# A change to a kernel

A Trainium2 kernel in Tile. Each change is traced through the code before it is run; then its result is given, and at the end why.

## The inputs

From the reference program:

~~~python
D_MODEL = 1024
BATCH = 1
SEQ = 128
DEPTH = 1
DEC_BATCH = 1
DEC_SEQ = 512
PAST_LEN = 128
GRID_W = 64
D_A = 512
NH_A = 4
DH_A = D_A // NH_A
CHUNK = 128
D_B = 512
CONV_W = 31
D_FF = 2816
FFN_CONV = 3
N_MOD = 6
SPLIT_SIZES = (D_A, D_A, D_A, D_A, NH_A, NH_A, NH_A, NH_A, 2 * D_B, D_MODEL, D_MODEL)
IN_COLS = 4 * D_A + 4 * NH_A + 2 * D_B + 2 * D_MODEL
FORGET_BIAS = 3.0
EPS = 1e-6
kernel_name = "hybrid_mlstm_conformer_dit_step"
_first_inputs = setup_inputs
_narrow_inputs = setup_inputs
~~~

The reference program's inputs, by name, type and shape:

~~~text
x_prompt: float32 [1, 128, 1024]
x_sample: float32 [1, 512, 1024]
c: float32 [1, 1024]
state_C: float32 [1, 1, 2, 4, 128, 128]
state_n: float32 [1, 1, 2, 4, 128]
state_m: float32 [1, 1, 2, 4]
c_ctx: float32 [1024]
w_ada: float32 [1, 1024, 6144]
b_ada: float32 [1, 6144]
norm1_g: float32 [1, 1024]
w_in: float32 [1, 1024, 5136]
b_in: float32 [1, 5136]
mlstm_norm_g: float32 [1, 512]
w_proj_a: float32 [1, 512, 1024]
conv_dw_w: float32 [1, 31, 512]
conv_dw_b: float32 [1, 512]
conv_ln_g: float32 [1, 512]
conv_ln_b: float32 [1, 512]
w_proj_b: float32 [1, 512, 1024]
w_out: float32 [1, 1024, 1024]
norm2_g: float32 [1, 1024]
w_up: float32 [1, 1024, 5632]
ffn_dw_w: float32 [1, 3, 3, 2816]
ffn_dw_b: float32 [1, 2816]
w_down: float32 [1, 2816, 1024]
final_norm_g: float32 [1024]
~~~

## The kernel

This version passes the check below. Parts that the changes do not touch are left out, as marked.

~~~python
from contextlib import ExitStack
import numpy as np
import concourse.bass as bass
import concourse.tile as tile
from concourse import mybir
from concourse._compat import with_exitstack
F32 = mybir.dt.float32
F32R = mybir.dt.float32r
BF16 = mybir.dt.bfloat16
AF = mybir.ActivationFunctionType
ALU = mybir.AluOpType
P = 128
D = 1024
KD = D // P
NCTX = 128
NLAT = 512
T = NCTX + NLAT
TH = T // 2
NH = 4
NCH = T // P
CONV_W = 31
PADW = 15
TF = 656
D_FF = 2816
NF = D_FF // P
NFH = NF // 2
GRID_W = 64
ROWP = GRID_W + 1
NROW = NLAT // GRID_W
GF = NCTX + 1 + NROW * ROWP
EPS = 1e-6
QS = float(P) ** -0.5
BIG = 1e30
_COLS = {}
_n = 0
for _name, _w in [("c", 16), ("b_ada", 48), ("norm1_g", 8), ("b_q", 4), ("b_k", 4), ("b_o", 4), ("b_gi", 1),
                  ("b_gf", 1), ("b_ua", 4), ("b_ub", 4), ("b_ga", 8), ("b_gb", 8), ("mlstm_g", 4),
                  ("conv_b", 4), ("ln_g", 4), ("ln_b", 4), ("conv_w", 4 * CONV_W), ("norm2_g", 8),
                  ("ffn_b", NF), ("ffn_w", NF * 9), ("final_g", 8), ("m0", 1)]:
    _COLS[_name] = (_n, _n + _w)
    _n += _w
NCOLS = _n
NSEL = 128 + 128 + 4 + 8 + 8
NMASK = 2 * 128
ROUNDS = [list(range(6 * r, 6 * r + 6)) for r in range(3)]
LASTF = list(range(18, NF))
UPS = [list(range(0, 7)), list(range(7, 13)), list(range(13, 19)), list(range(19, NF))]
NPR = 3
FORMS = ["A11", "S1", "S2", "A12", "S3", "S4", "A22"]
READS = [("S1", "S3", "A22"), ("A11", "S2", "A12", "S3", "S4")]
FW_ = NPR * P
NA = 38
NA2 = 21
NAD = 4
HOLE = 600.0
NB = 15
NC2 = 11
SLACK = 450.0
ROOM = 400.0
COLD = 0.0
TL = 384
SLACK_FFN = -1000.0
MARGIN = 0.0
NFST = 256
NAD1 = 6
NST = 3
NWT = 3
FIRST = [("u", 0), ("u", 4), ("g", 0), ("k", 0)]
ORDER = [("u", 0), ("g", 0), ("k", 0), ("q", 0), ("k", 1), ("q", 1), ("u", 1), ("v", 0), ("u", 2), ("u", 3),
         ("k", 2), ("q", 2), ("k", 3), ("q", 3), ("v", 1), ("o", 0), ("o", 1), ("o", 2), ("o", 3)]
BRANCH = [(w[0], int(w[1])) for w in
          "g0 g1 a0 a1 g2 a2 g3 a3 b0 b1 g4 a4 b2 g5 a5 b3 g6 a6 b4 g7 a7 b5 b6 b7".split()]
def _blocks():
    b = []
    held = {0: 2, 1: 3}
    for k in range(KD):
        b += [(nm, k, m) for nm, m in FIRST]
    for nm, m in ORDER:
        if nm == "v":
            held[len(b) // GB] = len(b) // GB + NWT
            held[len(b) // GB + 1] = 0
            b += [("v", k, 2 * m + i) for k in range(KD) for i in range(2)]
# ... lines 83 to 86 left out
    for nm, m in BRANCH:
# ... lines 88 to 94 left out
    for nm in ("upA", "upB"):
# ... lines 96 to 98 left out
    for i, fs in enumerate(UPS):
# ... lines 100 to 102 left out
        if i < len(ROUNDS):
            ev, od_ = ROUNDS[i][0::2], ROUNDS[i][1::2]
            for q in range(4):
                pairs[len(b) // GB] = (i, q)
                for m in (2 * q + 1, 2 * q):
                    n = [("dn", k, m) for k in ev] + [("dn", k, m) for k in od_]
                    b += n + n[:GB - len(n)]
        else:
            for nm, npre in (("dnA", 3), ("dnB", 0)):
                b += [(nm, f, m) for m in range(npre) for f in LASTF[:-1]]
                b += [(nm, LASTF[-1], m) for m in range(npre)]
                b += [(nm, f, m) for m in range(npre, 8) for f in LASTF]
    return b, held, pairs
GB = 8
BLOCKS, HELD, PAIRS = _blocks()
NSTART = 2
NGRP = -(-len(BLOCKS) // GB)
UNITS = []
for _g in range(NGRP):
    if _g in PAIRS:
        UNITS += [("f", _g, _j) for _j in range(len(FORMS))]
    elif _g - 1 not in PAIRS:
        UNITS.append(("c", _g, 0))
UNIT_AT = {_u: _i for _i, _u in enumerate(UNITS)}
class _Timed:
    def __init__(self, eng, order, key):
        self._eng, self._order, self._key = eng, order, key
    def __getattr__(self, name):
        fn = getattr(self._eng, name)
        def call(*args, **kw):
            ops = [a for a in (*args, *kw.values()) if hasattr(a, "tensor")]
            if self._key == "V":
                self._order.before(ops)
            self._order.issue(self._key, name, ops, args, kw)
            return fn(*args, **kw)
        return call
class _Order:
    LAT = 150.0
    SETS = {AF.Sqrt: 0, AF.Exp: 1, AF.Tanh: 1, AF.Ln: 2, AF.Gelu_apprx_tanh: 3}
    def __init__(self):
        self.free = {"Q": 1700.0}
        self.ready = {}
        self.side = []
        self.bg = {}
        self.line = None
        self.filling = False
        self.table = None
        self.hold = False
        self.slack = SLACK
        self.used = {}
        self.rings = {}
        self.avail = {}
    @property
    def now(self):
        return self.free.get("PE", 0.0)
    @staticmethod
    def _size(ap):
        n = 1
        for d in ap.shape[1:]:
            n *= d
        return n
    def cost(self, key, name, ops, args, kw):
        n = self._size(ops[0])
        if key == "PE":
            n = self._size(ops[2])
            if name == "transpose":
                return n / 1.2
            if ops[2].tensor.dtype == F32:
                return n / (2.4 if kw.get("tile_position") is not None else 0.6) + 10
            return n / 2.4 + 3 if n >= 256 or ops[2].tensor.dtype == BF16 else 213.0
        points = sum(57 for a in ops[1:] if self._size(a) == 1 < n)
        if key == "S":
            f = ([a for a in (*args, *kw.values()) if isinstance(a, AF)] or [AF.Copy])[0]
            c = 51 + n / 1.2 + 93 * ("accum_out" in kw) + 45 * (f != AF.Copy) + (48 if points else 0)
            if f in self.SETS and self.SETS[f] != self.table:
                self.table = self.SETS[f]
                c += 1283
            return c
        if key == "V":
            fast = name in ("tensor_scalar", "tensor_copy", "memset")
            if name == "reciprocal":
                return 70 + 6.2 * n
            return 70 + points + n / (1.92 if fast else 0.96)
        if key == "G":
            return 70 + n * 1.1
        return ops[0].shape[0] * n * 4 / 360.0
    def issue(self, key, name, ops, args, kw):
        out, ins = ops[0], ops[1:]
        acc = kw.get("accum_out")
        t = max([self.free.get(key, 0.0)] + [self.ready.get(a.tensor.name, 0.0) for a in ins if a is not acc])
        if key == "Q":
            t = max(t, self.now)
        t = max(t, self.avail.pop(out.tensor.name, 0.0))
        if key in ("V", "S", "G"):
            t = max(t, self.ready.get(out.tensor.name, 0.0) - self.LAT)
        t += self.cost(key, name, ops, args, kw) * (2 if key == "PE" and t < COLD else 1)
        self.free[key] = t
        done = t + (2000.0 if key == "Q" else self.LAT)
        for a in (out,) if acc is None else (out, acc):
            self.ready[a.tensor.name] = done
        for a in ops:
            self.used[a.tensor.name] = max(done, self.used.get(a.tensor.name, 0.0))
        if self.line is not None and key in ("V", "S", "G"):
            self.line[0] = max(self.line[0], done)
    def ring(self, key, tile_, bufs):
        names = self.rings.setdefault(key, [])
        names.append(tile_.tensor.name)
        if len(names) > bufs:
            self.avail[names[-1]] = self.used.get(names[-1 - bufs], 0.0)
        return tile_
    def force(self, t):
        while not t[2]:
            self._go(t)
    def before(self, ops):
        while self.idle_work() and not self.filling:
            t = max(self.ready.get(a.tensor.name, 0.0) for a in ops[1:] or ops)
            if t < self.free.get("V", 0.0) + HOLE:
                break
            self.fill()
    def spawn(self, gen):
        t = [0.0, gen, False]
        self.side.append(t)
        self._go(t)
        return t
    def _go(self, t):
        outer, self.line = self.line, t
        t[0] = self.now
        try:
            wait = next(t[1])
            t[0] = max(t[0] if wait is None else wait, self.now + 50.0)
        except StopIteration:
            t[2] = True
            self.side.remove(t)
        self.line = outer
    def until(self, *tiles):
        while True:
            t = max(self.ready.get(a.tensor.name, 0.0) for a in tiles) + MARGIN
            if t <= self.now:
                return
            yield t
    def room(self, key):
        while self.free.get(key, 0.0) > self.now + ROOM:
            yield self.free[key] - ROOM
    def step(self):
        for t in list(self.side):
            if not t[2] and t[0] <= self.now:
                self._go(t)
        while self.idle_work() and self.free.get("V", 0.0) < self.now + (SLACK if min(self.bg) < 20 else self.slack):
            self.fill()
    def finish_one(self):
        first = min((s for s in self.side if s is not self.line), key=lambda s: s[0])
        self.free["PE"] = max(self.now, first[0])
        self._go(first)
        self.step()
    def finish(self, *tasks):
        for t in tasks:
            while not t[2]:
                self.finish_one()
    def idle_work(self):
        return any(lane < 20 or not self.hold for lane in self.bg)
    def later(self, tag, fn, lane=0):
        self.bg.setdefault(lane, []).append((tag, fn))
    def fill(self):
        outer, self.line = self.line, None
        self.filling = True
        lane = min(self.bg, key=lambda k: k // 10)
        work = self.bg.pop(lane)
        work.pop(0)[1]()
        if work:
            self.bg[lane] = work
        self.line = outer
        self.filling = False
    def waits(self, tag):
        return any(t == tag for work in self.bg.values() for t, _ in work)
    def need(self, tag):
        while self.waits(tag):
            self.fill()
@with_exitstack
def tile_trunk(
# ... lines 282 to 290 left out
    ada2_d: bass.AP,
    w_d: bass.AP,
    cst_d: bass.AP,
    yT: bass.AP,
    ocst: bass.AP,
    om: bass.AP,
):
    nc = tc.nc
    od = _Order()
    V, S, G, PE, Q = (_Timed(e, od, k) for e, k in ((nc.vector, "V"), (nc.scalar, "S"), (nc.gpsimd, "G"),
                                                    (nc.tensor, "PE"), (nc.sync, "Q")))
    cp = ctx.enter_context(tc.tile_pool(name="cp", bufs=1))
    ap = ctx.enter_context(tc.tile_pool(name="ap", bufs=NA))
    sp = ctx.enter_context(tc.tile_pool(name="sp", bufs=NST))
    wp = ctx.enter_context(tc.tile_pool(name="wp", bufs=NWT))
    sm = ctx.enter_context(tc.tile_pool(name="sm", bufs=2))
    pools = {}
    def psum_pools(nmm, nps, banks):
        if pools:
            pools["stack"].close()
        pools["stack"] = st = ExitStack()
        pools["nmm"], pools["nps"], pools["banks"] = nmm, nps, banks
        od.rings.clear()
        pools["mm"] = st.enter_context(tc.tile_pool(name=f"mm{nmm}", bufs=nmm, space=bass.MemoryType.PSUM))
        pools["ps"] = st.enter_context(tc.tile_pool(name=f"ps{nps}", bufs=nps, space=bass.MemoryType.PSUM))
    psum_pools(2, 4, 2)
    ctx.enter_context(tc.manual_schedule())
    first = ExitStack()
    adp = first.enter_context(tc.tile_pool(name="adp", bufs=2 * NAD1))
    def A(shape, dt=F32, name="a"):
        return ap.tile(shape, dt, tag="A", name=name)
    def small(shape, name):
        if shape[1] >= 64:
            return A(shape, name=name)
        return sm.tile(shape, F32, tag=name, name=name)
    def mm_ps():
        if pools["banks"] == 1:
            return mm_bank(), mm_bank()
        return od.ring("mm", pools["mm"].tile([P, 2, 512], F32, tag="mm", name="mm"), pools["nmm"])
    def mm_bank():
        return od.ring("mm", pools["mm"].tile([P, 512], F32, tag="mm", name="mm"), pools["nmm"])
    def bank(pt, h):
        return pt[h][:, 0:TH] if isinstance(pt, tuple) else pt[:, h, 0:TH]
    def ps():
        return od.ring("ps", pools["ps"].tile([P, 512], F32, tag="ps", name="ps"), pools["nps"])
    def halves(t):
        return t[:, 0:T].rearrange("p (h n) -> p h n", h=2)
    HALF = [slice(0, TH), slice(TH, T)]
    cols = cp.tile([P, NCOLS], F32, name="cols")
    sel = cp.tile([P, NSEL], F32, name="sel")
# ... lines 341 to 343 left out
    def col(name, i=0):
        a = _COLS[name][0] + i
        return cols[:, a:a + 1]
    def colr(name):
        a, b = _COLS[name]
        return cols[:, a:b]
    bidx = {b: i for i, b in enumerate(BLOCKS)}
    stage = {}
    ready = {}
    lines = {}
    live = {}
    raws = {}
    def load(g, must=True):
        if g in stage or g in ready or g in raws or g >= NGRP:
            return
        while len(live) >= NST:
            if not must:
                return
            od.force(next(t for t in lines.values() if not t[2]))
        t = od.ring("st", sp.tile([P, GB * P], F32, tag="st", name="wst"), NST)
        n = 2 * FW_ if g in PAIRS or g - 1 in PAIRS else GB * P
        Q.dma_start(t[:, 0:n], w_d[g, :, 0:n])
        stage[g] = t
        live[g] = 1 if n == GB * P else len(READS[g not in PAIRS])
    def prep(g):
        if g in ready or g >= NGRP:
            return
        load(g)
        src = stage.pop(g)
        hi = od.ring("wh", wp.tile([P, GB * P], F32R, tag="wh", name="wh"), NWT)
        lo = od.ring("wl", wp.tile([P, GB * P], F32R, tag="wl", name="wl"), NWT)
        def parts():
            yield from od.until(src)
            S.activation(hi, src, AF.Copy)
            yield
            V.tensor_sub(lo, src, hi.bitcast(F32))
            live.pop(g)
        ready[g] = (hi, lo)
        lines[g] = od.spawn(parts())
    sums_, form_at = {}, {}
    def prep_form(g, j):
        u = ("f", g, j)
        if u in form_at:
            return
        for gg in (g, g + 1):
            if gg not in raws:
                load(gg)
                raws[gg] = stage.pop(gg)
        t2, t1 = raws[g], raws[g + 1]
        a21, a22, a11, a12 = t2[:, 0:FW_], t2[:, FW_:2 * FW_], t1[:, 0:FW_], t1[:, FW_:2 * FW_]
        tag = ("wh", "wl")[UNIT_AT[u] % 2]
        w = od.ring(tag, wp.tile([P, GB * P], F32R, tag=tag, name=tag), NWT)
        hi, lo = w[:, 0:FW_], w[:, 512:512 + FW_]
        nm = FORMS[j]
        def parts():
            yield from od.until(t1, t2)
            if nm[0] == "A":
                src = {"A11": a11, "A12": a12, "A22": a22}[nm]
            else:
                while nm in ("S2", "S4") and (g, {"S2": "S1", "S4": "S2"}[nm]) not in sums_:
                    yield
                src = sums_[g, nm] = A([P, FW_], name="sf")
                if nm == "S1":
                    V.tensor_add(src, a21, a22)
                else:
                    x, y = {"S2": (sums_.get((g, "S1")), a11), "S3": (a11, a21), "S4": (a12, sums_.get((g, "S2")))}[nm]
                    V.tensor_sub(src, x, y)
                if nm in ("S2", "S4"):
                    sums_.pop((g, {"S2": "S1", "S4": "S2"}[nm]))
                if nm in ("S3", "S4"):
                    sums_.pop((g, nm))
                yield
            S.activation(hi, src, AF.Copy)
            yield
            V.tensor_sub(lo, src, hi.bitcast(F32))
            for gg in (g, g + 1):
                if nm in READS[gg - g]:
                    live[gg] -= 1
                    if not live[gg]:
                        live.pop(gg)
        if nm == "A22":
            raws.pop(g), raws.pop(g + 1)
        form_at[u] = (hi, lo)
        lines[u] = od.spawn(parts())
    def ahead(i):
        room = 2 * NWT
        while i < len(UNITS):
            kind, g, j = UNITS[i]
            room -= 2 if kind == "c" else 1
            if room < 0:
                break
            if kind == "c":
                prep(g)
            else:
                prep_form(g, j)
            i += 1
        n = 0
        while i < len(UNITS) and n < NST - 1:
            kind, g, j = UNITS[i]
            for gg in (g,) if kind == "c" else (g, g + 1):
                if n < NST - 1 and gg not in raws:
                    load(gg, False)
                    n += 1
            i += 1 if kind == "c" else len(FORMS) - j
    def form(g, j):
        u = ("f", g, j)
        ahead(UNIT_AT[u])
        od.force(lines.pop(u))
        return form_at[u]
    state = {"g": -1}
    def W(b, width=P):
# ... lines 455 to 468 left out
        hi, lo = ready[g]
        return hi[:, o * P:o * P + width], lo[:, o * P:o * P + width]
    def three(out, whl, xhl, first, last, shared=0, again=False):
        (wh, wl), (xh, xl) = whl, xhl
        for i, (o, s) in enumerate(out):
# ... lines 474 to 482 left out
        od.step()
    def mtile(mat, m, ks, xs, pt=None, first=True, last=True):
        pt = mm_ps() if pt is None else pt
        outs = [(bank(pt, h), HALF[h]) for h in range(2)]
        for i, k in enumerate(ks):
            three(outs, W((mat, k, m)), xs[i], first and i == 0, last and i == len(ks) - 1)
        return pt
    def views(pt, t, rows=slice(0, P)):
        if isinstance(pt, list):
            return [(a[rows], t[:, s]) for a, s in pt]
        if isinstance(pt, tuple):
            return [(bank(pt, h)[rows], t[:, HALF[h]]) for h in range(2)]
        return [(pt[rows, :, 0:TH], halves(t))]
    def split(src, name, hi=None, lo=None):
        hi = A([P, T], F32R, name + "h") if hi is None else hi
        lo = A([P, T], F32R, name + "l") if lo is None else lo
        S.activation(hi, src, AF.Copy)
        V.tensor_sub(lo, src, hi.bitcast(F32))
        return hi, lo
    ones32 = cp.tile([P, 32], F32, name="ones32")
    V.memset(ones32, 1.0)
    epsc = cp.tile([P, 1], F32, name="epsc")
    V.memset(epsc, EPS)
    bgrp = T // 4
    def colsum_into(pc, tile_, n, first, last):
        for g in range(4):
            PE.matmul(pc[32 * g:32 * g + 32, 0:n], lhsT=ones32, rhs=tile_[:, g * n:(g + 1) * n],
                      start=first, stop=last, tile_position=(0, 32 * g))
    def bcast(r, n):
        out = []
        for h in range(2):
            pt = ps()
            for j in range(2):
                g = 2 * h + j
                PE.matmul(pt[:, j * n:(j + 1) * n], lhsT=sel[:, 256 + g:257 + g].to_broadcast([P, P]), rhs=r,
                          start=True, stop=True)
            out.append(pt[:, 0:2 * n])
        return out
    def rstd(src, w, scale, name):
        y = small([P, w], name + "y")
        S.activation(y, src, AF.Sqrt, scale=scale, bias=epsc)
        v = small([P, w], name + "v")
        V.tensor_scalar(v, src, scale, EPS, op0=ALU.mult, op1=ALU.add)
        V.reciprocal(y, y)
        t = small([P, w], name + "t")
        V.tensor_mul(t, y, y)
        V.scalar_tensor_tensor(t, t, -0.5, v, op0=ALU.mult, op1=ALU.mult)
        V.scalar_tensor_tensor(y, t, 1.5, y, op0=ALU.add, op1=ALU.mult)
        return y
    def sqrt_table():
        t = small([P, 1], "warm")
        S.activation(t, epsc, AF.Sqrt)
# ... lines 535 to 543 left out
    def ada1_load(j):
        t = [adp.tile([P, 4, 256], F32, tag="ad1", name="adst") for _ in range(2)]
        for i in range(2):
            Q.dma_start(t[i], ada1_d[j, :, 4 * i:4 * i + 4, :])
        adst[j] = t
# ... lines 549 to 565 left out
    sc_pad = cp.tile([P, KD, 32], F32, name="sc_pad")
    V.memset(sc_pad, 0.0)
    V.tensor_scalar(sc_pad[:, :, 0:2], th.rearrange("p (k c) -> p k c", c=2), 0.5, None, op0=ALU.mult)
    mods = cp.tile([P, 48, 2], F32, name="mods")
    sc1p = cp.tile([P, 8], F32, name="sc1p")
    V.tensor_scalar(sc1p, colr("b_ada")[:, 8:16], 1.0, None, op0=ALU.add)
    halfc = cp.tile([P, 40], F32, name="halfc")
    HC = {}
    o = 0
    for nm in ("b_ua", "b_ub", "b_o", "mlstm_g", "ln_g", "ln_b", "b_ga", "b_gb"):
# ... lines 576 to 580 left out
    def hcol(name, i):
        return halfc[:, HC[name] + i:HC[name] + i + 1]
    a1 = cp.tile([P, 8, 2], F32, name="a1")
# ... lines 584 to 644 left out
        for i, (nm, m) in enumerate(FIRST):
# ... lines 646 to 648 left out
    def tile_of(nm, m):
        return pu[FIRST.index((nm, m))] if (nm, m) in FIRST else mtile(nm, m, range(KD), hs)
# ... lines 651 to 653 left out
        for src, dst in views(pa, y):
# ... lines 655 to 657 left out
        for src, dst in views(pb, t):
# ... lines 659 to 663 left out
    def glu_out(m, t, y, g):
        yield from od.until(t)
        V.scalar_tensor_tensor(g[:, 0:NCTX], t[:, 0:NCTX], 1.0, y[:, 0:NCTX], op0=ALU.add, op1=ALU.mult)
        V.scalar_tensor_tensor(g[:, NCTX + PADW:T + PADW], t[:, NCTX:T], 1.0, y[:, NCTX:T],
                               op0=ALU.add, op1=ALU.mult)
        add_conv(m, g)
    z = [None] * 4
    MID = CONV_W // 2
    def conv_tap(m, g, j):
        d = j - MID
        w = col("conv_w", m * CONV_W + j)
        if d == 0:
            z[m] = A([P, TF], name="z")
            S.activation(z[m], g, AF.Identity, scale=w, bias=col("conv_b", m))
        else:
            a, b = max(0, -d), TF - max(0, d)
            V.scalar_tensor_tensor(z[m][:, a:b], g[:, a + d:b + d], w, z[m][:, a:b],
                                   op0=ALU.mult, op1=ALU.add)
    def add_conv(m, g):
        for j in [MID] + [j for j in range(CONV_W) if j != MID]:
            od.later("conv", lambda m=m, g=g, j=j: conv_tap(m, g, j), 10 + m % 2)
        conv_in.append(m)
    conv_in = []
    modp = cp.tile([P, 32, 2, 2], F32, name="modp")
    cb = []
    def ada_cond():
        for c in range(2):
            for i in range(2):
                t = A2([P, 512], name="cb")
                Q.dma_start(t, crow_d[c:c + 1, 512 * i:512 * i + 512].to_broadcast([P, 512]))
                e = A2([P, 512], name="cbt")
                S.activation(e, t, AF.Tanh, scale=0.5)
                cb.append(t)
                od.later("cond", lambda t=t, e=e: V.scalar_tensor_tensor(t, e, 1.0, t, op0=ALU.add, op1=ALU.mult), 20)
    adq = {}
    def ada_load(n):
        if n < 64:
            t, i = divmod(n, 2)
            st = adp2.tile([P, 512], F32, tag="ad", name="ad")
            Q.dma_start(st, ada2_d[t, :, 512 * i:512 * i + 512])
            adq[n] = st
    def ada_tile(n, c):
        t, i = divmod(n, 2)
        if n not in adq:
            ada_load(n)
        st = adq[n]
        junk = sm.tile([P, 512], BF16, tag="junk", name="junk", bufs=2)
        V.scalar_tensor_tensor(junk, st, 0.5, cb[2 * c + i], op0=ALU.mult, op1=ALU.mult,
                               accum_out=modp[:, t, i, c:c + 1])
        if c == 1:
            adq.pop(n)
            ada_load(n + NAD)
    def ada_done(a, b):
        V.tensor_add(mods[:, 16 + a:16 + b, :], modp[:, a:b, 0, :], modp[:, a:b, 1, :])
        V.tensor_add(mods[:, 16 + a:16 + b, :], mods[:, 16 + a:16 + b, :],
                     colr("b_ada")[:, 16 + a:16 + b].unsqueeze(2).to_broadcast([P, b - a, 2]))
    mid = ExitStack()
    mc = mid.enter_context(tc.tile_pool(name="mc", bufs=1))
    bp = mid.enter_context(tc.tile_pool(name="bp", bufs=NB))
    cp2 = mid.enter_context(tc.tile_pool(name="cp2", bufs=NC2))
    vp = mid.enter_context(tc.tile_pool(name="vp", bufs=2 * NCH))
    P1 = P + 1
    def B(shape, name):
        return bp.tile(shape, F32, tag="B", name=name)
    def C2(shape, name):
        return cp2.tile(shape, F32, tag="C", name=name)
    kT = {}
    qT = {}
    bqs = cp.tile([P, 4], F32, name="bqs")
    V.tensor_scalar(bqs, colr("b_q"), QS, None, op0=ALU.mult)
    def kq_tile(nm, m):
        pt = tile_of(nm, m)
        t = A([P, T], name=nm)
        for src, dst in views(pt, t):
            if nm == "k":
                S.activation(dst, src, AF.Identity, bias=col("b_k", m))
            else:
                S.activation(dst, src, AF.Identity, scale=QS, bias=bqs[:, m:m + 1])
        (kT if nm == "k" else qT)[m] = t
# ... lines 743 to 745 left out
    for p in range(2):
        for c in range(NCH):
            t = vp.tile([P, 2, P1], F32, tag="v", name="va")
# ... lines 749 to 751 left out
    def v_tile(p):
        for c in range(NCH):
            o = mm_ps()[:, 0, 0:256]
            tok = slice(c * P, (c + 1) * P)
            for k in range(KD):
                three([(o, slice(0, 256))], (hs[k][0][:, tok], hs[k][1][:, tok]), W(("v", k, 2 * p), 256),
                      k == 0, k == KD - 1)
            V.tensor_tensor(va[p, c][:, :, 0:P], o.rearrange("p (a b) -> p a b", a=2),
                            vb[:, 256 * p:256 * p + 256].rearrange("p (a b) -> p a b", a=2), op=ALU.add)
        vdone.append(p)
    GR = 64
    FW, BW = slice(0, 4), slice(32, 36)
    ca = mc.tile([P, NCH, P], F32, name="ca")
    ej = mc.tile([P, NCH, GR], F32, name="ej")
    decb = mc.tile([P, 8, NCH], F32, name="decb")
    ones64 = mc.tile([GR, P], F32, name="ones64")
    V.memset(ones64, 1.0)
    MR = A([P, T], F32R, name="MR")
    IR = A([P, T], F32R, name="IR")
    def gates(pg):
        gi = A([GR, T], name="gi")
        for src, dst in views(pg, gi, slice(0, GR)):
            S.activation(dst, src, AF.Identity, bias=col("b_gi")[0:GR])
        az = A([GR, T], name="az")
        for src, dst in views(pg, az, slice(GR, P)):
            S.activation(dst, src, AF.Abs, bias=col("b_gf")[GR:P])
        lf = A([GR, T], name="lf")
        for src, dst in views(pg, lf, slice(GR, P)):
            V.tensor_scalar(dst, src, col("b_gf")[GR:P], 0.0, op0=ALU.add, op1=ALU.min)
        S.activation(az, az, AF.Exp, scale=-1.0)
        S.activation(az, az, AF.Ln, bias=1.0)
# ... lines 783 to 791 left out
        M = A([GR, T], name="M")
# ... lines 793 to 842 left out
        for src, dst in ((M, MR), (inter, IR)):
# ... lines 844 to 860 left out
    Ca = mc.tile([P, 8, P + 1], F32, name="Ca")
# ... lines 862 to 864 left out
    maskb = mc.tile([P, 2, 4, P], BF16, name="maskb")
    for d in range(2):
        V.tensor_copy(maskb[:, d], mk0[:, d * P:(d + 1) * P].unsqueeze(1).to_broadcast([P, 4, P]))
    identb = mc.tile([P, P], BF16, name="identb")
    V.tensor_copy(identb, ident)
    selM = mc.tile([P, 8], F32R, name="selM")
# ... lines 871 to 874 left out
    PR = {}
# ... lines 876 to 919 left out
    def scan(p, d):
# ... lines 921 to 923 left out
        row = 32 * d
        def pre(c, last):
            V.tensor_mul(E[c][:, d], kq[c][:, 1], E[c][:, d])
            if last:
                return None
            kw = C2([P, 2, P], "kw")
            for i, h in enumerate(hd):
                S.activation(kw[:, i, :], kq[c][:, 0, i, :], AF.Copy, scale=ca[:, c, GR + row + h:GR + row + h + 1])
            return kw
        kw = pre(order[0], False)
        for n, c in enumerate(order):
# ... lines 935 to 956 left out
            rd = sm.tile([P, 2], F32, tag="rd", name="rd", bufs=4)
# ... lines 958 to 975 left out
    def square(p, c):
        yield from od.until(hf_[p, c])
        sq = C2([P, 2, P], "hsq")
        for i in range(2):
            S.activation(sq[:, i, :], hf_[p, c][:, i, :], AF.Square, accum_out=sa_[p][:, c, i:i + 1])
# ... lines 981 to 983 left out
        while not all(t[2] for t in t_sq[p]):
# ... lines 985 to 987 left out
        while any(h not in sgo for h in hd):
# ... lines 989 to 1028 left out
    def conv_norm():
        while len(conv_in) < 4 or od.waits("conv"):
            yield
        yield from od.until(*z)
# ... lines 1033 to 1059 left out
        while not all(t[2] for t in ts_):
# ... lines 1061 to 1066 left out
        S.activation(z[m], z[m], AF.Identity, scale=hcol("ln_g", m), bias=hcol("ln_b", m))
# ... lines 1068 to 1075 left out
        hi, lo = zs[m] = A([P, T], F32R, "zh"), A([P, T], F32R, "zl")
# ... lines 1077 to 1081 left out
    def gate_tile(nm, m):
        pt = mtile(nm, m, range(KD), hs)
        t = A2([P, T], name=nm) if m in (2, 3) else A([P, T], name=nm)
        for src, dst in views(pt, t):
            S.activation(dst, src, AF.Tanh, scale=0.5, bias=hcol("b_" + nm, m))
        sgt[nm, m] = t
    def o_tile(m):
        pt = mtile("o", m, range(KD), hs)
        t = A([P, T], name="sgo")
        S.activation(halves(t), pt[:, :, 0:TH], AF.Tanh, scale=0.5, bias=hcol("b_o", m))
        S.activation(t, t, AF.Identity, scale=hcol("mlstm_g", m), bias=hcol("mlstm_g", m))
        sgo[m] = t
    t_gates = t_ml = None
    for nm, m in ORDER:
# ... lines 1096 to 1107 left out
    mg = []
    ap2 = adp2 = None
    def A2(shape, dt=F32, name="b"):
        return ap2.tile(shape, dt, tag="B", name=name)
    def close_mid():
        nonlocal ap2, adp2
        od.finish(t_ml)
        od.finish(*t_ho)
        mid.close()
        ap2 = ctx.enter_context(tc.tile_pool(name="ap2", bufs=NA2))
        adp2 = ctx.enter_context(tc.tile_pool(name="adp2", bufs=NAD))
        ada_cond()
        for n in range(NAD):
            ada_load(n)
        for n in range(64):
            tag = ("g1", "m2", "m2", "g2")[n // 16]
            for c in range(2):
                od.later(tag, lambda n=n, c=c: ada_tile(n, c), 20)
# ... lines 1126 to 1128 left out
    def project(m, nm, src):
        pt = mtile(nm, m, range(4), src)
        t = sgt["ga" if nm == "pa" else "gb", m]
        for src, dst in views(pt, t):
            V.scalar_tensor_tensor(dst, dst, 1.0, src, op0=ALU.add, op1=ALU.mult)
    for nm, m in BRANCH:
        if nm == "g":
# ... lines 1136 to 1149 left out
    def pieces(s):
        return [(c, max(a, s.start), min(b, s.stop)) for c, a, b in ((0, 0, NCTX), (1, NCTX, T))
                if max(a, s.start) < min(b, s.stop)]
    def mhalf(mat, m, ks, xs, s, pt=None, first=True, last=True):
        pt = mm_bank()[:, 0:s.stop - s.start] if pt is None else pt
        for i, k in enumerate(ks):
            three([(pt, s)], W((mat, k, m)), xs[i], first and i == 0, last and i == len(ks) - 1)
        return pt
    def residual(xj, pt, gate, s):
        for c, a, b in pieces(s):
            V.scalar_tensor_tensor(xj[:, a:b], pt[:, a - s.start:b - s.start], gate[:, c:c + 1], xj[:, a:b],
                                   op0=ALU.mult, op1=ALU.add)
# ... lines 1162 to 1166 left out
    def square_sum(m, s, sums, name):
        sq = A([P, s.stop - s.start], name=name)
        S.activation(sq, x2[m][:, s], AF.Square)
        if m in (0, KD - 1):
            sums.append(sq)
            return
        yield from od.until(sq)
        V.tensor_add(sums[0], sums[0], sq)
    def sums_in(sums, adds, n):
        while not all(t[2] for t in adds):
            yield
        pc = ps()
        for i in range(2):
            yield from od.until(sums[i])
            colsum_into(pc, sums[i], n, i == 0, i == 1)
        return pc[:, 0:n]
    def bcast_part(r):
        pt = ps()
        n = r.shape[1]
        for g in range(4):
            PE.matmul(pt[:, g * n:(g + 1) * n], lhsT=sel[:, 256 + g:257 + g].to_broadcast([P, P]), rhs=r,
                      start=True, stop=True)
        return pt[:, 0:4 * n]
    a2 = cp.tile([P, 8, 2], F32, name="a2")
# ... lines 1191 to 1208 left out
        while not all(t[2] for t in ts_):
            yield
        od.hold = h == 0
# ... lines 1212 to 1226 left out
    g1h = cp.tile([P, 8, 2], F32, name="g1h")
# ... lines 1228 to 1247 left out
    def lat_rows(t):
        return t[:, NCTX + 1:GF].rearrange("p (r w) -> p r w", w=ROWP)
    acts = {}
    def ffn_tap(f, g, acc, i):
        L0 = NCTX + 1
        dh, dw = TAPS[i]
        off = dh * ROWP + dw
        if dh == 0:
            a, b = max(0, -dw), GF - max(0, dw)
        else:
            a, b = max(L0, L0 - dh * ROWP), min(GF, GF - dh * ROWP)
            b = min(b, GF - off)
        V.scalar_tensor_tensor(acc[:, a:b], g[:, a + off:b + off], col("ffn_w", 9 * f + 4 + 3 * dh + dw),
                               acc[:, a:b], op0=ALU.mult, op1=ALU.add)
    TAPS = [(0, 0)] + [(dh, dw) for dh in (0, -1, 1) for dw in (-1, 0, 1) if dh or dw]
    accs = {}
    t_act = {}
    def ffn_gate(f, pgt):
        od.need(("ffn", f - 2))
        g = gb_[f % 2]
        S.activation(g[:, 0:NCTX], bank(pgt, 0)[:, 0:NCTX], AF.Copy)
        S.activation(lat_rows(g)[:, 0:3, 0:GRID_W], bank(pgt, 0)[:, NCTX:TH].rearrange("p (r w) -> p r w", w=GRID_W), AF.Copy)
        S.activation(lat_rows(g)[:, 3:8, 0:GRID_W], bank(pgt, 1).rearrange("p (r w) -> p r w", w=GRID_W), AF.Copy)
        accs[f] = acc = A([P, TF], name="acc")
        S.activation(acc[:, 0:GF], g[:, 0:GF], AF.Identity, scale=col("ffn_w", 9 * f + 4), bias=col("ffn_b", f))
        for i in range(1, 9):
            od.later(("ffn", f), lambda i=i: ffn_tap(f, g, acc, i), f % 2)
    def ffn_out(f, pvt):
        while od.waits(("ffn", f)):
            yield
        acc = accs.pop(f)
        yield from od.until(acc)
        ge = A([P, T], name="ge")
        S.activation(ge[:, 0:NCTX], acc[:, 0:NCTX], AF.Gelu_apprx_tanh)
        S.activation(ge[:, NCTX:T].rearrange("p (r w) -> p r w", w=GRID_W), lat_rows(acc)[:, :, 0:GRID_W],
                     AF.Gelu_apprx_tanh)
        yield
        for src, dst in views(pvt, ge):
            V.tensor_mul(dst, dst, src)
        if f in LASTF:
            hi, lo = A2([P, T], F32R, "ah"), A2([P, T], F32R, "al")
            yield
            S.activation(hi, ge, AF.Copy)
            yield
            V.tensor_sub(lo, ge, hi.bitcast(F32))
            acts[f] = (hi, lo)
            return
        yield
        yield from pair_forms(f, ge)
    xf, ges, xlive = {}, {}, [0]
    def x_form(p, nm, src):
        if xlive[0] < (NA2 if g2_in else NA2 - 4):
            t = A2([P, 2, TH], F32R, "xf")
            xlive[0] += 1
            xa2.append(p // 3)
        else:
            t = A([P, 2, TH], F32R, "xf")
        S.activation(t[:, 0, :], src, AF.Copy)
        yield
        V.tensor_sub(t[:, 1, :], src, t[:, 0, :].bitcast(F32))
        xf[p, nm] = (t[:, 0, :], t[:, 1, :])
    xa2, g2_in = [], []
    def pair_forms(f, ge):
        p = f // 2
        b1, b2 = ge[:, HALF[0]], ge[:, HALF[1]]
        if f % 2 == 0:
            t = A([P, 2, TH], name="tf")
            V.tensor_sub(t[:, 0, :], b2, b1)
            ges[p] = (ge, t)
            yield from x_form(p, "B11", b1)
            yield from x_form(p, "T1", t[:, 0, :])
            return
        while (p, "T1") not in xf:
            yield
        ge0, t = ges.pop(p)
        u = A([P, 2, TH], name="tg")
        V.tensor_sub(t[:, 1, :], b2, t[:, 0, :])
        V.tensor_sub(u[:, 0, :], b2, ge0[:, HALF[1]])
        V.tensor_sub(u[:, 1, :], b1, t[:, 1, :])
        for nm, src in (("T2", t[:, 1, :]), ("B21", b1), ("T3", u[:, 0, :]), ("B22", b2), ("T4", u[:, 1, :])):
            yield from x_form(p, nm, src)
    def ffn_act(f, pvt):
        t_act[f] = od.spawn(ffn_out(f, pvt))
    def ffn_tile(f):
        ffn_gate(f, mtile("up", f, range(KD), h2))
        if f - 2 in t_act:
            od.finish(t_act[f - 2])
        ffn_act(f, mtile("up", NF + f, range(KD), h2))
    def act(f):
        od.finish(t_act[f])
        return acts[f]
    def dn(fn, mat, m, fs, *args, **kw):
        pt = kw.pop("pt", None)
        first, last = kw.pop("first", True), kw.pop("last", True)
        for i, f in enumerate(fs):
            pt = fn(mat, m, [f], [act(f)], *args, pt=pt, first=first and i == 0, last=last and i == len(fs) - 1)
        return pt
    od.slack = SLACK_FFN
    first3 = [0, NF, 1]
    pts = [mm_ps() for _ in first3]
    for h in range(2):
        mat, rng = ("upA", "upB")[h], HALF[h]
        for j in range(KD):
            while (h, j) not in h2_in:
                od.finish_one()
            for pt, m in zip(pts[:2], first3):
                mhalf(mat, m, [j], [h2[j]], rng, pt=bank(pt, h), first=j == 0, last=j == KD - 1)
        if h == 1:
            ffn_gate(0, pts[0])
            ffn_act(0, pts[1])
        mhalf(mat, 1, range(KD), h2, rng, pt=bank(pts[2], h))
    ffn_gate(1, pts[2])
    ffn_act(1, mtile("up", NF + 1, range(KD), h2))
    dn_groups = {v: g for g, v in PAIRS.items()}
    def dn_round(r):
        fs = ROUNDS[r]
        for f in fs:
            od.finish(t_act[f])
        if r == 0:
            od.need("g2")
            g2_in.append(True)
        for q in range(4):
            g, m1, m2 = dn_groups[r, q], 2 * q, 2 * q + 1
            pa, pb, pd = (mm_bank()[:, 0:TH] for _ in range(3))
            for pt, wn, xn, opens, outs in (
                    (pa, "A11", "B11", True, [(m1, 0)]),
                    (pb, "S1", "T1", True, [(m2, 1)]),
                    (pa, "S2", "T2", False, [(m1, 1)]),
                    (pd, "A12", "B21", True, [(m1, 0)]),
                    (pa, "S3", "T3", False, [(m2, 1)]),
                    (pb, "S4", "B22", False, [(m1, 1)]),
                    (pa, "A22", "T4", False, [(m2, 0)])):
                hi, lo = form(g, FORMS.index(wn))
                for i in range(NPR):
                    o = slice(i * P, (i + 1) * P)
                    three([(pt, slice(0, TH))], (hi[:, o], lo[:, o]), xf[fs[2 * i] // 2, xn],
                          opens and i == 0, i == NPR - 1, again=not opens)
                form_at.pop(("f", g, FORMS.index(wn)))
                for m, h in outs:
                    residual(x2[m], pt, g2c[:, m, :], HALF[h])
        for k in [k for k in xf if k[0] // 3 == r]:
            xf.pop(k)
        n = xa2.count(r)
        xlive[0] -= n
        xa2[:] = [v for v in xa2 if v != r]
    for i, fs in enumerate(UPS):
        for f in fs[2:] if i == 0 else fs:
            ffn_tile(f)
        if i < len(ROUNDS):
            dn_round(i)
    ks = LASTF
    PARTS = [slice(0, TL), slice(TL, T)]
    def final(h, sums, adds):
        s = PARTS[h]
        n = (s.stop - s.start) // 4
        pc = yield from sums_in(sums, adds, n)
        r3 = rstd(pc, n, 1.0 / D, "rs")
        yield
        yield from od.until(r3)
        rb = bcast_part(r3)
        if h == 0:
            for j in range(KD):
                V.scalar_tensor_tensor(x2[j][:, s], x2[j][:, s], col("final_g", j), rb, op0=ALU.mult, op1=ALU.mult)
                Q.dma_start(yT[j, :, s], x2[j][:, s])
                yield
            return
        for j in range(0, KD, 2):
            t = A([P, 2, 4 * n], name="yo")
            for i in range(2):
                V.scalar_tensor_tensor(t[:, i, :], x2[j + i][:, s], col("final_g", j + i), rb,
                                       op0=ALU.mult, op1=ALU.mult)
            Q.dma_start(yT[j:j + 2, :, s].rearrange("j p n -> p j n"), t)
# ... lines 1420 to 1435 left out
def _columns(v):
    v = np.asarray(v)
    r = v.reshape(-1, v.shape[-1] // P, P)
    return np.transpose(r, (2, 0, 1)).reshape(P, -1)
def _layout(inputs):
# ... lines 1441 to 1448 left out
    at = 0
    for nm, w in (("q", 512), ("k", 512), ("v", 512), ("o", 512), ("if", 4), ("ff", 4), ("ib", 4), ("fb", 4),
                  ("u", 1024), ("ga", 1024), ("gb", 1024)):
# ... lines 1452 to 1454 left out
    def put(name, v):
        s = _COLS[name]
        cols[:, s[0]:s[1]] = v
# ... lines 1458 to 1460 left out
    for nm in ("q", "k", "o", "ga", "gb"):
# ... lines 1462 to 1512 left out
    for nm, key in (("wo", "w_out"), ("up", "w_up"), ("dn", "w_down")):
# ... lines 1514 to 1517 left out
    for i, (nm, k, m) in enumerate(BLOCKS):
        w[i] = mats[nm][k * P:(k + 1) * P, m * P:(m + 1) * P]
    a["w"] = np.ascontiguousarray(np.transpose(w.reshape(NGRP, GB, P, P), (0, 2, 1, 3))).reshape(NGRP, P, GB * P)
    C = f["state_C"][0, 0].reshape(8, P, P)
# ... lines 1522 to 1524 left out
_INS = ["xT", "cols", "crow", "sel", "mask", "vbias", "ada1", "ada2", "w", "cst"]
_OUTS = [("yT", (KD, P, T)), ("ocst", (P, 8, P + 1)), ("om", (64, 1))]
def kernel(**inputs):
# ... lines 1528 to 1532 left out
    for name in _INS:
        a = np.ascontiguousarray(lay[name])
        arrays[f"in_{name}"] = a
        args.append(nc.dram_tensor(f"in_{name}", a.shape, mybir.dt.from_np(a.dtype), kind="ExternalInput").ap())
    for name, shape in _OUTS:
        args.append(nc.dram_tensor(f"out_{name}", shape, F32, kind="ExternalOutput").ap())
# ... lines 1539 to 1552 left out
~~~

## The check

Each version is built for the chip and then run in the instruction-level simulator with its race detector on. The run must end, and the outputs must be finite and agree with the reference within bounds. A version can fail by a data race, a semaphore race, a deadlock, NaN or inf, wrong values, a read of memory that it has not written, or a refusal by the build. The simulator fills memory that was never written with NaN and refuses most reads of bytes that still belong to an earlier tile. Tile gives a tile its slot at its first write; tiles of one tag take their slots in the order in which the code first writes them, while other ready work may be reordered; a deadlock over slots is found when the kernel is built.

## Change 1, to the kernel above

~~~diff
--- before.py
+++ after.py
@@ -42,9 +42,9 @@
 NCOLS = _n
 NSEL = 128 + 128 + 4 + 8 + 8
 NMASK = 2 * 128
-ROUNDS = [list(range(6 * r, 6 * r + 6)) for r in range(3)]
-LASTF = list(range(18, NF))
-UPS = [list(range(0, 7)), list(range(7, 13)), list(range(13, 19)), list(range(19, NF))]
+ROUNDS = [list(range(6 * r, 6 * r + 6)) for r in range(2)]
+LASTF = list(range(12, NF))
+UPS = [list(range(0, 7)), list(range(7, 13)), list(range(13, NF))]
 NPR = 3
 FORMS = ["A11", "S1", "S2", "A12", "S3", "S4", "A22"]
 READS = [("S1", "S3", "A22"), ("A11", "S2", "A12", "S3", "S4")]
@@ -60,6 +60,7 @@
 COLD = 0.0
 TL = 384
 SLACK_FFN = -1000.0
+ROUND_SLACK = -3000.0
 MARGIN = 0.0
 NFST = 256
 NAD1 = 6
@@ -123,6 +124,8 @@
         UNITS += [("f", _g, _j) for _j in range(len(FORMS))]
     elif _g - 1 not in PAIRS:
         UNITS.append(("c", _g, 0))
+TWICE = {_g for _g in range(NGRP) if all(nm == "up" and m % NF >= 2 for nm, k, m in BLOCKS[_g * GB:_g * GB + GB])}
+SLOTS = ["wf"] * 4 + ["wh", "wl"] * 3
 UNIT_AT = {_u: _i for _i, _u in enumerate(UNITS)}
 class _Timed:
     def __init__(self, eng, order, key):
@@ -148,7 +151,7 @@
         self.filling = False
         self.table = None
         self.hold = False
-        self.slack = SLACK
+        self.slack = self.tap_slack = SLACK
         self.used = {}
         self.rings = {}
         self.avail = {}
@@ -190,14 +193,16 @@
         out, ins = ops[0], ops[1:]
         acc = kw.get("accum_out")
         t = max([self.free.get(key, 0.0)] + [self.ready.get(a.tensor.name, 0.0) for a in ins if a is not acc])
-        if key == "Q":
+        if key in ("Q", "R"):
             t = max(t, self.now)
+        if key == "R":
+            t = max(t, self.ready.get(out.tensor.name, 0.0))
         t = max(t, self.avail.pop(out.tensor.name, 0.0))
         if key in ("V", "S", "G"):
             t = max(t, self.ready.get(out.tensor.name, 0.0) - self.LAT)
         t += self.cost(key, name, ops, args, kw) * (2 if key == "PE" and t < COLD else 1)
         self.free[key] = t
-        done = t + (2000.0 if key == "Q" else self.LAT)
+        done = t + {"Q": 2000.0, "R": 6000.0}.get(key, self.LAT)
         for a in (out,) if acc is None else (out, acc):
             self.ready[a.tensor.name] = done
         for a in ops:
@@ -247,7 +252,7 @@
         for t in list(self.side):
             if not t[2] and t[0] <= self.now:
                 self._go(t)
-        while self.idle_work() and self.free.get("V", 0.0) < self.now + (SLACK if min(self.bg) < 20 else self.slack):
+        while self.idle_work() and self.free.get("V", 0.0) < self.now + (self.tap_slack if min(self.bg) < 20 else self.slack):
             self.fill()
     def finish_one(self):
         first = min((s for s in self.side if s is not self.line), key=lambda s: s[0])
@@ -297,8 +302,8 @@
 ):
     nc = tc.nc
     od = _Order()
-    V, S, G, PE, Q = (_Timed(e, od, k) for e, k in ((nc.vector, "V"), (nc.scalar, "S"), (nc.gpsimd, "G"),
-                                                    (nc.tensor, "PE"), (nc.sync, "Q")))
+    V, S, G, PE, Q, GQ = (_Timed(e, od, k) for e, k in ((nc.vector, "V"), (nc.scalar, "S"), (nc.gpsimd, "G"),
+                                                        (nc.tensor, "PE"), (nc.sync, "Q"), (nc.gpsimd, "R")))
     cp = ctx.enter_context(tc.tile_pool(name="cp", bufs=1))
     ap = ctx.enter_context(tc.tile_pool(name="ap", bufs=NA))
     sp = ctx.enter_context(tc.tile_pool(name="sp", bufs=NST))
@@ -315,7 +320,7 @@
         pools["ps"] = st.enter_context(tc.tile_pool(name=f"ps{nps}", bufs=nps, space=bass.MemoryType.PSUM))
     psum_pools(2, 4, 2)
     ctx.enter_context(tc.manual_schedule())
-    first = ExitStack()
+    first, last = ExitStack(), ctx.enter_context(ExitStack())
     adp = first.enter_context(tc.tile_pool(name="adp", bufs=2 * NAD1))
     def A(shape, dt=F32, name="a"):
         return ap.tile(shape, dt, tag="A", name=name)
@@ -375,12 +380,22 @@
         def parts():
             yield from od.until(src)
             S.activation(hi, src, AF.Copy)
+            if g in TWICE:
+                S.activation(lo, src, AF.Copy, scale=-1.0)
+                live.pop(g)
+                GQ.dma_start(lo, w_d[g], accum_op=ALU.add)
+                return
             yield
             V.tensor_sub(lo, src, hi.bitcast(F32))
             live.pop(g)
         ready[g] = (hi, lo)
         lines[g] = od.spawn(parts())
     sums_, form_at = {}, {}
+    wf = []
+    CAPS = {"wh": NWT, "wl": NWT, "wf": 4}
+    def slot(u):
+        r, q = PAIRS[u[1]]
+        return SLOTS[(q * len(FORMS) + u[2]) % len(SLOTS)]
     def prep_form(g, j):
         u = ("f", g, j)
         if u in form_at:
@@ -391,9 +406,10 @@
                 raws[gg] = stage.pop(gg)
         t2, t1 = raws[g], raws[g + 1]
         a21, a22, a11, a12 = t2[:, 0:FW_], t2[:, FW_:2 * FW_], t1[:, 0:FW_], t1[:, FW_:2 * FW_]
-        tag = ("wh", "wl")[UNIT_AT[u] % 2]
-        w = od.ring(tag, wp.tile([P, GB * P], F32R, tag=tag, name=tag), NWT)
-        hi, lo = w[:, 0:FW_], w[:, 512:512 + FW_]
+        tag = slot(u)
+        w = od.ring(tag, (wf[0] if tag == "wf" else wp).tile([P, 2 * FW_ if tag == "wf" else GB * P], F32R, tag=tag,
+                                                             name=tag), CAPS[tag])
+        hi, lo = w[:, 0:FW_], w[:, FW_:2 * FW_]
         nm = FORMS[j]
         def parts():
             yield from od.until(t1, t2)
@@ -414,8 +430,13 @@
                     sums_.pop((g, nm))
                 yield
             S.activation(hi, src, AF.Copy)
-            yield
-            V.tensor_sub(lo, src, hi.bitcast(F32))
+            if nm[0] == "A":
+                S.activation(lo, src, AF.Copy, scale=-1.0)
+                gg, o = {"A11": (g + 1, 0), "A12": (g + 1, FW_), "A22": (g, FW_)}[nm]
+                GQ.dma_start(lo, w_d[gg, :, o:o + FW_], accum_op=ALU.add)
+            else:
+                yield
+                V.tensor_sub(lo, src, hi.bitcast(F32))
             for gg in (g, g + 1):
                 if nm in READS[gg - g]:
                     live[gg] -= 1
@@ -426,12 +447,14 @@
         form_at[u] = (hi, lo)
         lines[u] = od.spawn(parts())
     def ahead(i):
-        room = 2 * NWT
+        room = dict(CAPS)
         while i < len(UNITS):
             kind, g, j = UNITS[i]
-            room -= 2 if kind == "c" else 1
-            if room < 0:
+            tags = ("wh", "wl") if kind == "c" else (slot(UNITS[i]),)
+            if any(not room[t] for t in tags) or kind == "f" and not wf:
                 break
+            for t in tags:
+                room[t] -= 1
             if kind == "c":
                 prep(g)
             else:
@@ -1115,7 +1138,7 @@
         od.finish(*t_ho)
         mid.close()
         ap2 = ctx.enter_context(tc.tile_pool(name="ap2", bufs=NA2))
-        adp2 = ctx.enter_context(tc.tile_pool(name="adp2", bufs=NAD))
+        adp2 = last.enter_context(tc.tile_pool(name="adp2", bufs=NAD))
         ada_cond()
         for n in range(NAD):
             ada_load(n)
@@ -1342,7 +1365,7 @@
         for i, f in enumerate(fs):
             pt = fn(mat, m, [f], [act(f)], *args, pt=pt, first=first and i == 0, last=last and i == len(fs) - 1)
         return pt
-    od.slack = SLACK_FFN
+    od.slack = SLACK
     first3 = [0, NF, 1]
     pts = [mm_ps() for _ in first3]
     for h in range(2):
@@ -1363,9 +1386,6 @@
         fs = ROUNDS[r]
         for f in fs:
             od.finish(t_act[f])
-        if r == 0:
-            od.need("g2")
-            g2_in.append(True)
         for q in range(4):
             g, m1, m2 = dn_groups[r, q], 2 * q, 2 * q + 1
             pa, pb, pd = (mm_bank()[:, 0:TH] for _ in range(3))
@@ -1393,8 +1413,16 @@
     for i, fs in enumerate(UPS):
         for f in fs[2:] if i == 0 else fs:
             ffn_tile(f)
+            if not wf and not od.waits("g2") or f == UPS[0][-2]:
+                od.need("g2")
+                if not wf:
+                    g2_in.append(True)
+                    last.close()
+                    wf.append(ctx.enter_context(tc.tile_pool(name="wf", bufs=4)))
         if i < len(ROUNDS):
+            od.tap_slack = ROUND_SLACK
             dn_round(i)
+            od.tap_slack = SLACK
     ks = LASTF
     PARTS = [slice(0, TL), slice(TL, T)]
     def final(h, sums, adds):
~~~

### Trace

1. The hunks, in order.
- `ROUNDS`, `LASTF`, `UPS`: two paired rounds (f 0..11); `LASTF` grows from 4 to 10 entries (12..21). Touches `BLOCKS`, `PAIRS`, the count of `ah`/`al` tiles (tag "B" of `ap2`).
- `ROUND_SLACK`, `tap_slack`, key "R" in `issue`, `od.slack = SLACK`: the emission-order model.
- `TWICE`, `SLOTS`: groups of "up" blocks with `m % NF >= 2`; a ten-entry tag cycle.
- `GQ`: the GpSimd queue. `last`: a new ExitStack.
- `prep`: for `g in TWICE`, `lo` comes from a scaled ScalarE copy and an accumulating DMA from `w_d[g]`.
- `CAPS`, `slot`, `prep_form`: tag choice, new pool `wf`, `lo` moved to columns 384:768, the same DMA path for forms A11, A12, A22.
- `ahead`: room counted per tag.
- `adp2` moves to `last`; `od.need("g2")` moves into the `UPS` loop; pool `wf` with 4 slots opens there.

2. Is the new `lo` legal and ordered? `S.activation(lo, src, AF.Copy, scale=-1.0)` writes the F32R tile, giving -round(w). `GQ.dma_start(lo, w_d[g], accum_op=ALU.add)` has an F32 source and an F32R destination. The Trainium skill, page "DMA: Bandwidth & Descriptors", states that accumulate and cast belong to the GpSimd queue and that a float32r destination always casts. `GQ` wraps `nc.gpsimd`, so the engine fits both. The destination is SBUF, shape [128, 1024] on both sides. The page warns that an accumulate must not run beside another access of the same bytes; the ScalarE write, the DMA and the matmul reads all name one pool tile, and Tile orders those accesses.

3. Is the value right? The intended sum is w - round(w), the old `lo`. Offsets in `prep_form`: `a11` is `t1[:, 0:FW_]` with `t1 = raws[g + 1]`, mapped to `(g + 1, 0)`; `a12` to `(g + 1, FW_)`; `a22` is `t2[:, FW_:2 * FW_]`, mapped to `(g, FW_)`. All three agree. Whether the cast rounds the source before the add or the sum after it, the Trainium skill does not say; rounding before would leave `lo` at 0 and reduce precision. This stays open.

4. Does the dict-loop name `gg` or the counts in `live` break? `gg, o = ...` is local to `parts`, and the following `for gg in (g, g + 1)` rebinds it. The `live` decrements still run once per form, after both ScalarE reads of `src` are emitted. In `prep`, `live.pop(g)` follows the last read of `src`, so the staging slot is released after its readers.

5. Tags per form. `slot` gives index (7q + j) mod 10. q=0: wf wf wf wf wh wl wh. q=1 (7..13): wl wh wl wf wf wf wf. q=2 (14..20): wh wl wh wl wh wl wf. q=3 (21..27): wf wf wf wh wl wh wl. `ahead(i)` starts at the current unit with full room and stops at the first tag that is full, so the window from the current unit holds at most 3 wh, 3 wl, 4 wf. Earlier units have had their matmuls emitted. `hi` 0:384 and `lo` 384:768 fit the 768-wide `wf` tile and do not overlap. No cycle arises from these tags on the printed lines; `W` is left out.

6. Is `wf` open before the first form? `ahead` breaks on `kind == "f" and not wf`. For i=0 the loop runs f = 2..6, and `f == UPS[0][-2]` holds at f=5, so `od.need("g2")` and the pool opening happen by then, before `dn_round(0)`. `last.close()` follows the final `ada_tile`, the last reader of `adp2`. Space: `adp2` frees 4 × 2048 = 8192 bytes, `wf` takes 4 × 3072 = 12288, growth 4096 bytes. `ap` 38 × 2624 = 99712, `sp` 12288, `wp` 24576, `ap2` 21 × 2560 = 53760, `junk` 2048, `wf` 12288: 204672 of about 212992. `cp` and `sm` hold part of the 8320 left: `cols` has 506 columns, 2024 bytes, `sel` 1104, `sc_pad` 1024, `modp` 512, `mods` 384, about 5400 with the small ones, leaving about 2900 for `sm` and left-out tiles. The total cannot be closed; the margin is thin.

7. Slots of `ap2` (21) in the last phase. Each `f in LASTF` takes `A2` twice: 10 × 2 = 20 tiles, all held until the down blocks read them. The block order `[(nm, f, m) for m in range(npre, 8) for f in LASTF]` reads every f again for m=7 of "dnB", so all 20 are live together. The four `cb` tiles are released after "g2". The `xf` tiles of round 1 die in `dn_round(1)`. f=12 is issued in `UPS[1]`, and `dn_round(1)` finishes only f 6..11, so `ah`/`al` of f=12 can be written during the round while up to 21 `xf` tiles hold the tag: 3 pairs × 7 forms = 21. The old code had the same overlap with f=18 in round 2; on its own terms, the `B11` tiles are freed after the first products of q=3, and those matmuls must not sit behind a wait on `ah`.

8. Follow that suspicion. `xlive[0]` reaches 21 in round 1, since `g2_in` is set. `ffn_out(12)` waits until `od.waits(("ffn", 12))` clears. Under `tc.manual_schedule()` the emission order matters. If `S.activation(hi, ge, AF.Copy)` for f=12 is emitted in mid-round, it needs a slot of tag "B" that only q=3 frees; ScalarE is strict FIFO, and the forms of later q need ScalarE copies behind it, which would be a cycle. Two printed lines bear on it: `od.tap_slack = ROUND_SLACK` of -3000 delays the taps during the round, and `before` fills only on a VectorE hole of 600. A delay is not a bar. The earlier `SLACK` of 450 filled taps sooner, and the count was the same 21 plus 2, which disagrees with a 21-slot deadlock in the passing version. The count resolves thus: `xlive[0] -= n` resets to 0 after each round, so round 2 of the old code also held 21, unless forms of the next round began early; none did. Hence the passing version survived either because the scheduler may reorder the waiting write, or because of left-out lines. Tile lets other ready work be reordered, which breaks the cycle: the ScalarE form copies do not depend on `ah`.

9. After round 1: 20 `ah`/`al` tiles against 21 slots fit, provided no left-out line keeps two further `A2` tiles (for example in `h2` or `x2`, defined in left-out lines). Round 1 filling all 21 with `xf` indicates none is held.

10. Reads of `g2c`: written in left-out lines (1126 to 1128 region); `od.need("g2")` still precedes the first `residual(..., g2c[:, m, :], ...)`.

11. Weighing. No fault is certain on the printed lines. The riskiest new access is the accumulating DMA into the F32R `lo`, closed by `GQ` being `nc.gpsimd` and by Tile ordering on the tile; its rounding, and the builder's acceptance of cast with accumulate, remain open. Space is tight but not shown over. The forecast is a pass with moderate confidence, with a build refusal or wrong values next.

Verdict before the run: it passes the check (chance of passing: 52 in 100).

### Result

The version deadlocked.

~~~text
DeadlockException: Deadlock detected!
Tile ah_8339 (needed by I-8367, InstActivation from kernel.py::140) is waiting for a slot of tag 'B' of pool 'ap2' (bufs=21); all of that tag's slots are held by xf_7215, xf_7226, xf_7377, xf_7390, xf_7395, xf_7402, xf_7407, xf_7526, xf_7533, xf_7668, xf_7681, xf_7686, xf_7693, xf_7698, xf_7817, xf_7824, xf_8020, xf_8045, xf_8057, xf_8069, xf_8084.
Tile wst_8425 (needed by I-8426, InstDMACopy from kernel.py::140) is waiting for a slot of tag 'st' of pool 'sp' (bufs=3); all of that tag's slots are held by wst_8187, wst_8300, wst_8406.
If the tiles on a line above must be live at the same time, raise bufs= for their tag or give some of them another tag.
  line 1567, in kernel: with tile.TileContext(nc) as tc:
~~~

## Trying a fix

Pool 'ap2' line: ah_8339 finds all 21 tag 'B' slots held by xf tiles. Steps 7 and 8 describe this cycle, but step 8 then dismisses it. Formerly f=12, issued before dn_round(1), could find xlive at 21 and put its B11 and T1 in 'A'; round 2 then took 19 'B' slots, leaving two for f=18. The new LASTF makes f=12 write ah and al beside round 1, whose 3 x 7 forms fill all 21. Only that round's products free them, while its ScalarE form copies likely queue behind I-8367. Pool 'sp' line: wst_8425 waits on three staging tiles, likely the same cycle. Two slots must stay free; x_form is the place, since NA2 costs scarce space.

~~~diff
--- before.py
+++ after.py
@@ -1320,5 +1320,6 @@
     xf, ges, xlive = {}, {}, [0]
     def x_form(p, nm, src):
-        if xlive[0] < (NA2 if g2_in else NA2 - 4):
+        spare = 4 if not g2_in else 2 if p // 3 == len(ROUNDS) - 1 else 0
+        if xlive[0] < NA2 - spare:
             t = A2([P, 2, TH], F32R, "xf")
             xlive[0] += 1
~~~

With 19 slots for the last round's forms, ah and al of f=12 have two of the 21. At most 4 forms then sit in 'A' with f=6 issued early, and 2 in round 1, as before the change. No bytes are added. The ten pairs of LASTF need 20 of 21 slots later. Risks are an 'A' deadlock in left-out lines, and the untested rounding or races of the accumulating DMA, which the deadlock hid. Chance of passing: 66 in 100.

The patched version passed the check.

The run confirms that 'A' could take the extra forms; in the simulator the accumulating DMA showed neither a race nor a wrong value. It was not run on a chip. The patch cures the fault for the check and keeps the change whole, giving up two 'B' slots in the last paired round. Counting ah and al only where `ffn_out` takes them, with both still taken from 'B', would come too late: the message shows all 21 slots already held by `xf` tiles when ah asks for one. The queueing behind I-8367 was inferred.

## Why change 1 failed

What decides is the slot rule, which the message states: a tile waits while all slots of its tag are held. `tc.manual_schedule()`, under which ScalarE keeps the emission order, likely closes the cycle. Nothing in `x_form` reserved room for `ah` and `al`; the passing version was protected, likely, by its `else` branch, which moved early forms of the next round to `A`. In change 1 that branch could have spared two slots in round 1 as well, had f=6 emitted its first two forms while round 0 held 21. The message shows 21 `xf` tiles in 'B', so it did not. Likely `ROUND_SLACK`, which holds the taps back during a round, put those forms after round 0. The build stops the kernel.

On a chip. The build stops while the instructions are being ordered, so no program exists and nothing reaches a chip.

The trace in hindsight. Step 8 traced the cycle, then dismissed it on the passing code: "round 2 of the old code also held 21, unless forms of the next round began early; none did." That was unchecked. In the old code f=12 ends `UPS[1]`, is even and outside `LASTF`, so `pair_forms` can emit its first two forms in round 1. Nor does `xlive[0] -= n` reset the counter to 0, as step 8 says: it subtracts only the finished round's tiles in 'B', and early forms of the next round that lie there stay counted. Step 7's "same overlap" therefore need not be 21 plus 2. Step 8's two explanations of the old pass, reordering or left-out lines, missed this printed branch. Its remark that the form copies do not depend on `ah` holds for data only: they share ScalarE's queue with the waiting write.

Step 8 then assumed "Tile lets other ready work be reordered, which breaks the cycle", a possibility only, although it had itself noted `tc.manual_schedule()`; the result shows no such rescue.

In step 6, `cols` has 487 columns, 1948 bytes, not 506 and 2024. The open doubts on DMA rounding and space concern lines that the patched version keeps; they passed the build and the simulator.

To carry over. When a change moves which loop trips allocate from a pool tag that a counter guards, count every allocation of that tag, the uncounted ones included, at the fullest point, and recount the old code separately before using it as evidence. Under `tc.manual_schedule()`, a request beyond `bufs` whose release needs later work on the same engine should be forecast as a deadlock unless a printed line bars it.
